# A change to a kernel

A Trainium2 kernel in raw Bass. Each change is traced through the code before it is run; then its result is given, and at the end why.

## The inputs

From the reference program:

~~~python
D_MODEL = 1024
BATCH = 1
SEQ = 256
DEPTH = 2
ATTN_HEAD_DIM = 64
ATTN_HEADS = D_MODEL // (2 * ATTN_HEAD_DIM)
ATTN_WIDTH = ATTN_HEADS * 2 * ATTN_HEAD_DIM
Q_BLOCK = 128
NUM_BUCKETS = 32
MAX_EXACT = NUM_BUCKETS // 2
MAX_DISTANCE = 128
SSD_D_INNER = 2 * D_MODEL
SSD_HEAD_DIM = 64
SSD_HEADS = SSD_D_INNER // SSD_HEAD_DIM
SSD_GROUPS = 4
SSD_D_STATE = 128
SSD_CONV = 4
SSD_CHUNK = 128
SSD_CONV_DIM = SSD_D_INNER + 2 * SSD_GROUPS * SSD_D_STATE
SSD_IN_DIM = 2 * SSD_D_INNER + 2 * SSD_GROUPS * SSD_D_STATE + SSD_HEADS
FFN_DIM = D_MODEL * 7 // 2
N_EXPERTS = 8
TOP_K = 2
NORM_EPS = 1e-6
kernel_name = "hybrid_diffattn_ssd_moe"
_drawn_inputs = setup_inputs
def setup_inputs(seed: int = 0) -> dict:
    key = jax.random.key(seed)
    ks = iter(jax.random.split(key, 40))
    n_even = (DEPTH + 1) // 2
    n_odd = DEPTH // 2
    def nrm(shape, scale):
        return jax.random.normal(next(ks), shape, jnp.float32) * scale
    def gain(shape):
        return 1.0 + nrm(shape, 0.02)
    dt0 = jnp.exp(jax.random.uniform(next(ks), (n_odd, SSD_HEADS), jnp.float32)
                  * (math.log(0.1) - math.log(0.001)) + math.log(0.001))
    dt_bias = dt0 + jnp.log(-jnp.expm1(-dt0))
    a_log = jnp.log(jax.random.uniform(next(ks), (n_odd, SSD_HEADS), jnp.float32, minval=1.0, maxval=16.0))
    return {
        "x": nrm((BATCH, SEQ, D_MODEL), 1.0),
        "rel_bias": nrm((NUM_BUCKETS, ATTN_HEADS), 0.5),
        "norm_mix": gain((DEPTH, D_MODEL)),
        "norm_ffn": gain((DEPTH, D_MODEL)),
        "attn_w_in": nrm((n_even, D_MODEL, 3 * ATTN_WIDTH), D_MODEL ** -0.5),
        "attn_q_gain": gain((n_even, ATTN_HEAD_DIM)),
        "attn_k_gain": gain((n_even, ATTN_HEAD_DIM)),
        "attn_lambda": nrm((n_even, 4, ATTN_HEAD_DIM), 0.1),
        "attn_subln": gain((n_even, 2 * ATTN_HEAD_DIM)),
        "attn_w_out": nrm((n_even, ATTN_WIDTH, D_MODEL), ATTN_WIDTH ** -0.5),
        "ffn_w_gate": nrm((n_even, D_MODEL, FFN_DIM), D_MODEL ** -0.5),
        "ffn_w_up": nrm((n_even, D_MODEL, FFN_DIM), D_MODEL ** -0.5),
        "ffn_w_down": nrm((n_even, FFN_DIM, D_MODEL), FFN_DIM ** -0.5),
        "ssd_w_in": nrm((n_odd, D_MODEL, SSD_IN_DIM), D_MODEL ** -0.5),
        "ssd_conv_w": nrm((n_odd, SSD_CONV, SSD_CONV_DIM), SSD_CONV ** -0.5),
        "ssd_conv_b": nrm((n_odd, SSD_CONV_DIM), 0.02),
        "ssd_dt_bias": dt_bias,
        "ssd_a_log": a_log,
        "ssd_d": gain((n_odd, SSD_HEADS)),
        "ssd_norm": gain((n_odd, SSD_D_INNER)),
        "ssd_w_out": nrm((n_odd, SSD_D_INNER, D_MODEL), SSD_D_INNER ** -0.5),
        "moe_router": nrm((n_odd, D_MODEL, N_EXPERTS), D_MODEL ** -0.5),
        "moe_w_gate": nrm((n_odd, N_EXPERTS, D_MODEL, FFN_DIM), D_MODEL ** -0.5),
        "moe_w_up": nrm((n_odd, N_EXPERTS, D_MODEL, FFN_DIM), D_MODEL ** -0.5),
        "moe_w_down": nrm((n_odd, N_EXPERTS, FFN_DIM, D_MODEL), FFN_DIM ** -0.5),
    }
def setup_inputs(seed=0):
    import zlib
    import numpy as np
    out = dict(_drawn_inputs(seed))
    spreads = {}
    factors = {}
    for name, (base, spread) in spreads.items():
        noise = np.random.default_rng([zlib.crc32(name.encode()), seed]).standard_normal(out[name].shape)
        drawn = base * np.exp(spread * noise) if base else spread * noise
        out[name] = __import__('jax').numpy.asarray(drawn.astype(out[name].dtype))
    for name, factor in factors.items():
        out[name] = (out[name] * factor).astype(out[name].dtype)
    return out
~~~

## The kernel

This version passes the check below. Parts that the changes do not touch are left out, as marked.

~~~python
import math
from contextlib import ExitStack
import numpy as np
import concourse.bass as bass
from concourse import mybir
F32 = mybir.dt.float32
F32R = mybir.dt.float32r
I32 = mybir.dt.int32
ALU = mybir.AluOpType
ACT = mybir.ActivationFunctionType
AX_X = mybir.AxisListType.X
P = 128
D = 1024
KD = D // P
T = 256
TT = T // P
# ... lines 17 to 21 left out
GROUPS = 4
NSTATE = 128
SH = 32
HPG = SH // GROUPS
# ... lines 26 to 38 left out
SLOT = 4096
# ... lines 40 to 47 left out
NORM_MIX, NORM_FFN, CONV_B, SSD_NORM, SUBLN, Q_GAIN, K_GAIN = 0, 16, 32, 56, 72, 73, 74
# ... lines 49 to 85 left out
class Chain:
    def __init__(self, eng, sem):
        self.eng, self.sem, self.n = eng, sem, 0
    def link(self, ins):
        self.n += 1
        ins.then_inc(self.sem, 1)
        self.eng.wait_ge(self.sem, self.n)
class Banks:
# ... lines 94 to 97 left out
    def plan(self, name, bank, tile=None):
        self.at[name] = (bank, self.count[bank], self.fulls[bank], tile)
        self.count[bank] += 1
        self.fulls[bank] += tile is None
    def claim(self, pe, name):
        b, k = self.at[name][:2]
        if k:
            pe.wait_ge(self.free[b], k)
    def finish(self, ins, name):
        assert self.at[name][3] is None
        ins.then_inc(self.full[self.at[name][0]], 1)
    def ready(self, eng, name):
        b, _, k, tile = self.at[name]
        if tile:
            self.tile_end(eng, tile)
        else:
            eng.wait_ge(self.full[b], k + 1)
    def release(self, ins, name):
        ins.then_inc(self.free[self.at[name][0]], 1)
    def released(self, eng, name):
        b, k = self.at[name][:2]
        eng.wait_ge(self.free[b], k + 1)
# ... lines 120 to 154 left out
def hybrid_trunk(nc, x, rel_bias, norm_mix, norm_ffn, attn_w_in, attn_q_gain, attn_k_gain, attn_lambda,
# ... lines 156 to 165 left out
    with ExitStack() as ctx:
        def sb(name, shape, dt=F32):
            return ctx.enter_context(nc.sbuf_tensor(name, shape, dt))
        def sem(name):
            return ctx.enter_context(nc.semaphore(name))
# ... lines 171 to 179 left out
        tables = sb("tables", [P, 768])
# ... lines 181 to 187 left out
        h2 = act_parts(0, 2, KD, T)
        in2 = [act_parts(at, 2, 4, T) for at in (4096, 0, 2048)]
        hTg = act_parts(2048, 2, KD, SLOTS)
        ehidT = act_parts(2048 + 1536, 2, 2, 4, SLOTS)
        HEAD = KD * T
        SLOT_AT = 4 * HEAD
        mem = sb("mem", [P, SLOT_AT + RING * SLOT])
        xT = mem[:, 0:HEAD].rearrange("p (k t) -> p k t", k=KD)
        hT = mem[:, HEAD:2 * HEAD].rearrange("p (k t) -> p k t", k=KD)
# ... lines 197 to 200 left out
        def carve(spec, region, at, end):
            got = []
            for shape in spec:
                n = int(np.prod(shape))
                v = region[:, at:at + n]
                if len(shape) > 1:
                    names = " ".join("abc"[:len(shape)])
                    v = v.rearrange(f"p ({names}) -> p {names}", **{"abc"[i]: s for i, s in enumerate(shape)})
                got.append(v)
                at += n
            assert at <= end, (at, end)
            return got
        LAYER = (mem, 2 * HEAD, SLOT_AT + 3 * SLOT)
        qT, kT, V, oT, bias, A, L, lam_in, st, sqb, rq = carve(
            [(HEADS, T), (HEADS, T), (TT, D), (HEADS, T), (HEADS, T), (2, 384), (2, 2 * 384), (4 * HD,), (2, 16),
# ... lines 216 to 224 stand in the diff
        hankel = slot_mem(3)[:, TT * D:SLOT].rearrange("p (h t) -> p h t", h=HEADS)
        AT = slot_mem(3)[:, 0:HEADS * 384].rearrange("p (h n) -> p h n", h=HEADS)
# ... lines 227 to 232 stand in the diff
        lg, oh, tw, rj, cj, router = carve(
            [(TT, E), (4, TT * E), (12, TT * E), (TT, JOBS + 1), (TT, JOBS + 1), (KD, E)], tables, 0, 768)
        next_token, this_token = flag[0:SLOTS, 2:3], flag[0:SLOTS, 3:4]
        next_weight, this_weight = small[0:SLOTS, 41:42], small[0:SLOTS, 42:43]
        dense_in_slot = [sum(1 for n in range(1, ND) if DENSE_SLOT[n % DENSE_RING] == s) for s in range(RING)]
        def weights_landed(eng, n, q):
            slot = DENSE_SLOT[n % DENSE_RING]
# ... lines 240 to 251 left out
        def C(name, n=P):
            a, b = CONSTS[name]
            return cst[0:n, a:b]
        bank = [ctx.enter_context(nc.psum_tensor(f"bank{b}", [P, 512], F32)) for b in range(8)]
# ... lines 256 to 261 left out
        B = Banks(full, free, dense_tile_end)
        DENSE_NORM = {("attn_out", 1): 1, ("ffn_down", NC_F - 1): 2}
        CONV_TILES = [("ssd_b", 0), ("ssd_c", 0)] + [("ssd_x", t) for t in range(4)]
        B.plan("mix", 2)
        for i in range(4):
            B.plan(("x", i), 4 + i)
        B.plan("rowsB", 4), B.plan("rowsA", 5), B.plan("dcol", 6), B.plan("ubias", 7)
        B.plan(("ms", 0), 6)
        for at in range(28):
            if at == BIAS_AT:
                for i in range(4):
                    B.plan(("bias", i), 4 + i % 2)
            if at in QK_MEAN_AT:
                for hf in range(2):
                    B.plan(("qk_ms", 2 * QK_MEAN_AT[at] + hf), 6 + hf)
            if at in SCORES_AT:
                for m in range(2):
                    B.plan(("s", SCORES_AT[at], m), 4 + m)
            if at in TURN_AT:
                B.plan(("at", TURN_AT[at]), 6)
            if at in VALUES_AT:
                B.plan(("o", VALUES_AT[at]), VALUES_BANK[VALUES_AT[at]])
            if at in O_MEAN_AT:
                B.plan(("o_ms", O_MEAN_AT[at]), 6)
            if at % 4 == 0 and at < 24:
                t = at // 4
                for hf in range(2):
                    if t < 4:
                        B.plan(("qk", 2 * t + hf), 2 * (t % 2) + hf, ("attn_k" if t % 2 else "attn_q", t // 2))
                    else:
                        B.plan(("v", 2 * t - 8 + hf), 2 * (t % 2) + hf, ("attn_v", t - 4))
        for b in range(4):
            B.plan(("attn_acc", b), b, ("attn_out", 1) if b == 3 else None)
        B.plan(("ms", 1), 0)
        for c in range(NC_F):
            for hf in range(2):
                B.plan(("g", c, hf), 4 + hf, ("ffn_gate", c)), B.plan(("u", c, hf), 6 + hf, ("ffn_up", c))
        for b in range(4):
            B.plan(("ffn_acc", b), b, ("ffn_down", NC_F - 1) if b == 3 else None)
        B.plan(("ms", 2), 0), B.plan("dt", 1), B.plan("acs", 2)
        for i in range(12):
            B.plan(("conv", i), 4 + i % 4, CONV_TILES[i // 2])
        for g in range(GROUPS):
            B.plan(("xn", g, 0), 1), B.plan(("cb", g), 0), B.plan(("xn", g, 1), 2)
# ... lines 306 to 314 stand in the diff
        for b in range(4):
            B.plan(("ssd_acc", b), b, ("ssd_out", 3) if b == 3 else None)
        B.plan(("ms", 3), 4)
        for i in range(4):
            B.plan(("xnat", i), i)
        for i in range(4):
            B.plan(("hnat", i), 4 + i)
        B.plan("logits", 0), B.plan("rank", 1), B.plan("list0", 7)
        dense_uses = list(B.count)
        J = Banks(full, free, None)
        for c in range(NC_F):
            J.plan(("g", c), c % 2), J.plan(("hidT", c), 6)
        J.plan(("gather", 0), 1), J.plan(("gather", 1), 3)
        J.plan("list", 7)
# ... lines 329 to 369 left out
        taps_done = sem("taps_done")
        z_scaled = sem("z_scaled")
        rstd_ready = sem("rstd_ready")
        h_ready = sem("h_ready")
        qk_sq, qk_rstd = sem("qk_sq"), sem("qk_rstd")
        lam_dot, lam_exp, lam_ready = sem("lam_dot"), sem("lam_exp"), sem("lam_ready")
        logit_ready, p_ready, attn_ready = sem("logit_ready"), sem("p_ready"), sem("attn_ready")
        o_sq, o_rstd, o_ready, o_hi, o_lo = sem("o_sq"), sem("o_rstd"), sem("o_ready"), sem("o_hi"), sem("o_lo")
# ... lines 378 to 385 stand in the diff
        place_ready = sem("place_ready")
        list_ready, this_ready = sem("list_ready"), sem("this_ready")
        in_h_rows, in_hrow = sem("in_h_rows"), sem("in_hrow")
        summed = sem("summed")
        hg_hi = sem("hg_hi")
        hid_hi = sem("hid_hi")
        hid_ready = sem("hid_ready")
# ... lines 393 to 408 left out
        def view(kind, s):
            by_rows = kind.endswith("out") or kind.endswith("down")
            return slot_mem(s).rearrange("p (k n) -> p k n", k=4 if by_rows else KD)
        def expert_source(kind, c, e):
            if kind == "down":
                w = moe_w_down.rearrange("o e (c k p) n -> (o e) c p k n", k=4, p=P)
                return w[bass.ds(e, 1), c].rearrange("a p k n -> (a p) k n")
            w = (moe_w_gate if kind == "gate" else moe_w_up).rearrange("o e (k p) n -> (o e) p k n", p=P)
            return w[bass.ds(e, 1), :, :, 512 * c:512 * (c + 1)].rearrange("a p k n -> (a p) k n")
# ... lines 418 to 424 left out
        def _(sp):
# ... lines 426 to 439 left out
            sp.dma_start(small[0:SH, 16:17], ssd_d[0].rearrange("(n a) -> n a", a=1)).then_inc(in_misc, 16)
            sp.dma_start(relb[0:BUCKETS, :], rel_bias).then_inc(in_misc, 16)
            sp.dma_start(onehot[:, :], hot).then_inc(in_misc, 16)
            sp.dma_start(lam_in, attn_lambda.rearrange("o a d -> o (a d)").broadcast_to([P, 4 * HD])).then_inc(in_lam, 16)
# ... lines 444 to 450 left out
            def job_tiles(e, job, first):
                for m, (kind, c) in enumerate(ET):
# ... lines 453 to 455 left out
                    elif slot == 3:
                        B.ready(sp, ("y_ms", GROUPS - 1))
                    elif slot < 3:
                        sp.wait_ge(y_ready, GROUPS)
# ... lines 460 to 472 left out
        def _(pool):
            B.released(pool, "ubias")
            pool.dma_start(scratch[:, 0:NDIST], ubias[:, :]).then_inc(in_scratch, 16)
            pool.wait_ge(in_scratch, 16)
            pool.dma_start(hankel[:, :, :],
                           bass.AP(scratch.tensor, 0, [[1, P], [512, HEADS], [1, T]])).then_inc(in_hankel, 16)
            B.released(pool, ("attn_acc", 3))
            pool.dma_start(wdt[:, :, :], W_IN[:, 2 * DI + 2 * GROUPS * NSTATE:]
                           .rearrange("(k p) n -> p k n", p=P)).then_inc(in_dt, 16)
            pool.dma_start(alog[:, 0, :], ssd_a_log[0:1, :].broadcast_to([P, SH])).then_inc(in_dt, 16)
            pool.dma_start(alog[:, 1, :], ssd_dt_bias[0:1, :].broadcast_to([P, SH])).then_inc(in_dt, 16)
            pool.dma_start(router[:, :, :], moe_router[0].rearrange("(k p) n -> p k n", p=P)).then_inc(in_router, 16)
            pool.wait_ge(in_dt, 48)
            nc.gpsimd.tensor_tensor(wdt[:, :, :], wdt[:, :, :],
                                    colB[:, NORM_MIX + KD:NORM_MIX + 2 * KD].unsqueeze(2).broadcast_to([P, KD, SH]),
                                    ALU.mult).then_inc(wdt_ready, 1)
            for c in range(NC_F):
                for hf in range(2):
                    pool.wait_ge(gate_silu_done, 2 * c + hf + 1)
                    s_ = sg[:, 2 * (c % 2) + hf, :].rearrange("p (a t) -> p a t", a=2)
                    nc.gpsimd.tensor_tensor(s_, s_, rstd[:, 0:T].unsqueeze(1).broadcast_to([P, 2, T]),
                                            ALU.mult).then_inc(gate_scaled, 1)
            def scale_z(g):
                for hf in range(2):
                    B.released(pool, ("z", g, hf))
# ... lines 498 to 503 stand in the diff
                if g >= 2:
                    B.ready(pool, ("state", g - 2))
                nc.gpsimd.tensor_tensor(xw[:, g % 2, :].rearrange("p (h d) -> p h d", d=HD),
                                        xd[:, g % 2, 0:512].rearrange("p (h d) -> p h d", d=HD),
                                        w0[:, g * HPG:(g + 1) * HPG].unsqueeze(2).broadcast_to([P, HPG, HD]),
                                        ALU.mult).then_inc(xw_ready, 1)
# ... lines 510 to 516 stand in the diff
                                            ALU.mult).then_inc(ce_ready, 1)
            scale_z(GROUPS - 1)
            for i in range(4):
                B.released(pool, ("hnat", i))
            pool.dma_start(h_rows.rearrange("(a p) n -> p a n", p=P), hnat[:, :, :]).then_inc(in_h_rows, 16)
            for i in range(4):
                B.released(pool, ("xnat", i))
            pool.dma_start(out[0].rearrange("(a p) n -> p a n", p=P), xnat[:, :, :]).then_inc(summed, 16)
            pool.wait_ge(in_h_rows, 16)
            pool.wait_ge(summed, 16)
            def add_rows(job):
# ... lines 528 to 530 left out
                pool.indirect_dma_start(out[0], bass.IndirectOffsetOnAxis(this_token, 0), ynat[0:SLOTS, :], None,
                                        compute_op=ALU.add).then_inc(summed, 16)
            def fetch_rows(job):
# ... lines 534 to 536 left out
                pool.indirect_dma_start(hrow[0:SLOTS, :], None, h_rows, bass.IndirectOffsetOnAxis(next_token, 0))\
# ... lines 538 to 556 left out
        def _(pe):
            def mm(o, lhsT, rhs, start, stop, shared=False):
                return nc.tensor.matmul(o, lhsT, rhs, start=start, stop=stop, skip_group_check=shared)
# ... lines 560 to 564 left out
            def three(o, w, a, start, stop, shared=True):
                (w_h, w_l), (a_h, a_l) = w, a
                mm(o, w_h, a_h, start, False, shared)
                mm(o, w_h, a_l, False, False, shared)
                return mm(o, w_l, a_h, False, stop, shared)
            pe.wait_ge(in_ident, 16)
            pe.wait_ge(in_mix, 16)
            B.finish(nc.tensor.transpose(bank[2][:, 0:16], rows[0:16, 1, :], cst[0:16, 0:16]), "mix")
            pe.wait_ge(in_x, 16)
            for i in range(4):
                B.claim(pe, ("x", i))
# ... lines 576 to 630 left out
            def attention(at):
# ... lines 632 to 673 left out
                if at in VALUES_AT:
                    b = VALUES_AT[at]
                    B.claim(pe, ("o", b))
                    for tt in range(TT):
                        B.released(pe, ("v", 2 * (b // 2) + tt))
                    for h in (2 * b, 2 * b + 1):
                        B.released(pe, ("at", h))
                        o = bank[VALUES_BANK[b]][:, (h % 2) * T:(h % 2 + 1) * T]
                        mm(o, V[:, 0, h * P:(h + 1) * P], AT[:, h, 0:T], True, False)
                        last = mm(o[:, P:T], V[:, 1, h * P:(h + 1) * P], AT[:, h, T:T + P], False, True)
                    B.finish(last, ("o", b))
                if at in O_MEAN_AT:
                    b = O_MEAN_AT[at]
                    B.claim(pe, ("o_ms", b))
                    pe.wait_ge(o_sq, b + 1)
                    B.finish(mm(bank[6][:, :], C("mean_v"), hT[:, 2 * b:2 * b + 2, :], True, True), ("o_ms", b))
            for t in range(6):
                tile = DT[t]
                for q in range(4):
                    attention(4 * t + q)
                    if q == 0:
                        for i in (2 * t, 2 * t + 1):
                            B.claim(pe, ("qk", i) if t < 4 else ("v", i - 8))
                    if t < 4:
                        project(tile, (2 * (t % 2), 2 * (t % 2) + 1), q, 0 if t == 0 else None)
                    else:
                        for j in range(2):
                            w = parts(tile, q, j)
                            k = 2 * q + j
                            for tt in range(TT):
                                a_h, a_l = (h2[:, part, k, tt * P:(tt + 1) * P] for part in range(2))
                                o = bank[2 * (t % 2) + tt][:, :]
                                mm(o, a_h, w[0], k == 0, False)
                                mm(o, a_l, w[0], False, False)
                                last = mm(o, a_h, w[1], False, k == KD - 1)
# ... lines 709 to 711 left out
            for tile in DT[DENSE[("ffn_gate", 0)]:DENSE[("ffn_down", NC_F - 1)] + 1]:
# ... lines 713 to 715 left out
                else:
                    b0 = 4 if kind == "ffn_gate" else 6
                    for hf in range(2):
                        B.claim(pe, (kind[4], c, hf))
# ... lines 720 to 723 left out
            def step_products():
                pe.wait_ge(wdt_ready, 1)
                B.claim(pe, "dt")
                for b in range(4):
                    B.released(pe, ("ffn_acc", b))
                for tt in range(TT):
                    for k in range(KD):
                        last = mm(bank[1][:, tt * SH:(tt + 1) * SH], xT[:, k, tt * P:(tt + 1) * P], wdt[:, k, :],
                                  k == 0, k == KD - 1)
                B.finish(last, "dt")
            def decay_products():
                B.claim(pe, "acs")
# ... lines 736 to 741 stand in the diff
                for c in range(TT):
                    B.claim(pe, ("xn", g, c))
                    for b in range(4):
                        last = nc.tensor.transpose(bank[1 + c][:, b * P:(b + 1) * P],
                                                   xsT[:, 4 * g + b, c * P:(c + 1) * P], C("ident"))
                    B.finish(last, ("xn", g, c))
                    if c == 0:
                        B.claim(pe, ("cb", g))
                        for cc in range(TT):
                            mm(bank[0][:, cc * P:(cc + 1) * P], BT[:, g, cc * P:(cc + 1) * P],
                               CT[:, g, cc * P:(cc + 1) * P], True, True)
                        B.finish(nc.tensor.transpose(bank[0][:, T:T + P], BT[:, g, 0:P], C("ident")), ("cb", g))
            for t, tile in enumerate(CONV_TILES):
# ... lines 755 to 757 left out
                for hf in range(2):
                    B.claim(pe, ("conv", 2 * t + hf))
# ... lines 760 to 766 left out
                    project(tile, banks, q, 2 if t == 0 else None)
            for g in range(GROUPS):
                if g:
                    group_inputs(g)
                for hf in range(2):
                    B.claim(pe, ("z", g, hf))
                for q in range(2):
                    project(("ssd_z", g), (0, 3), q)
# ... lines 775 to 788 stand in the diff
                B.released(pe, ("state", g))
                for half in range(2):
                    B.claim(pe, ("y", g, half))
                    pe.wait_ge(m_ready, 4 * g + 2 * half + 2)
                    pe.wait_ge(ce_ready, 2 * g + half + 1)
                    for q in range(4):
                        o = bank[1 + half][HD * (q % 2):HD * (q % 2 + 1), (q // 2) * T:(q // 2 + 1) * T]
                        ch = (4 * half + q) * HD
                        mm(o[:, 0:P], xd[:, g % 2, ch:ch + HD], dec[:, 2 * half, q * P:(q + 1) * P], True, True)
                        mm(o[:, P:T], xd[:, g % 2, 512 + ch:512 + ch + HD], dec[:, 2 * half + 1, q * P:(q + 1) * P],
                           True, False)
                        last = mm(o[:, P:T], stS[:, g % 2, ch:ch + HD], eC[:, half, q * P:(q + 1) * P], False, True)
                    B.finish(last, ("y", g, half))
            for g in range(GROUPS):
                B.claim(pe, ("y_ms", g))
                pe.wait_ge(y_sq, g + 1)
                for b in range(4):
                    last = mm(bank[4 + g][:, 0:T], C("mean_g"), zr[:, 4 * g + b, :], b == 0, b == 3)
                B.finish(last, ("y_ms", g))
            for g in range(GROUPS):
                down("ssd_acc", ("ssd_out", g), g == 0, g == 3)
            mean_square(3)
            for i in range(4):
                tt, half = i // 2, i % 2
                B.claim(pe, ("xnat", i))
                for b in range(4):
                    last = nc.tensor.transpose(bank[i][:, b * P:(b + 1) * P], xT[:, 4 * half + b, tt * P:(tt + 1) * P],
                                               C("ident"))
                B.finish(last, ("xnat", i))
            pe.wait_ge(in_router, 16)
            B.claim(pe, "logits")
            for k in range(KD):
                pe.wait_ge(h_ready, k + 1)
                for tt in range(TT):
                    last = mm(bank[0][:, tt * E:(tt + 1) * E], hT[:, k, tt * P:(tt + 1) * P], router[:, k, :],
                              k == 0 and tt == 0, k == KD - 1 and tt == TT - 1, True)
            B.finish(last, "logits")
            for i in range(4):
                tt, half = i // 2, i % 2
                B.claim(pe, ("hnat", i))
                for b in range(4):
                    last = nc.tensor.transpose(bank[4 + i][:, b * P:(b + 1) * P],
                                               hT[:, 4 * half + b, tt * P:(tt + 1) * P], C("ident"))
                B.finish(last, ("hnat", i))
            B.claim(pe, "rank")
            pe.wait_ge(sel_ready, 1)
            sel = oh[:, 2, :]
            mm(bank[1][:, 0:E], C("before"), sel[:, 0:E], True, True)
            mm(bank[1][:, E:2 * E], C("ones"), sel[:, 0:E], True, False)
            mm(bank[1][:, E:2 * E], C("before"), sel[:, E:2 * E], False, True)
            mm(bank[1][:, 2 * E:3 * E], C("ones"), sel[:, 0:E], True, False)
            B.finish(mm(bank[1][:, 2 * E:3 * E], C("ones"), sel[:, E:2 * E], False, True), "rank")
# ... lines 841 to 932 left out
        def _(act):
            chain = Chain(act, act_step)
            fn = nc.scalar.activation
# ... lines 936 to 948 left out
            def squares(n):
                for b in range(4):
                    B.released(act, (SUMMED[n], b))
                    fn(hT[:, 2 * b:2 * b + 2, :], xT[:, 2 * b:2 * b + 2, :], ACT.Square).then_inc(sq_ready, 1)
            def token_rms(n, width):
# ... lines 954 to 958 left out
                fn(rstd[:, 0:width], rstd[:, 0:width], ACT.Exp, scale=-0.5).then_inc(rstd_ready, 1)
# ... lines 960 to 980 left out
            def attention(at):
                if at in SQUARES_AT:
                    for hf in range(2):
# ... lines 984 to 987 left out
                        fn(sqb[:, hf, :].rearrange("p (a t) -> p a t", a=2), qk_at(i), ACT.Square).then_inc(qk_sq, 1)
# ... lines 989 to 994 left out
                if at in QK_MEAN_AT:
                    for hf in range(2):
# ... lines 997 to 1002 left out
                        fn(rq[:, hf, :], rq[:, hf, :], ACT.Exp, scale=-0.5).then_inc(qk_rstd, 1)
                if at in TURN_AT:
                    h = TURN_AT[at]
                    B.ready(act, ("at", h))
                    B.release(nc.scalar.copy(AT[:, h, :], bank[6][:, 0:384]), ("at", h))
                if at in SCORES_AT:
                    h = SCORES_AT[at]
                    act.wait_ge(logit_ready, h + 1)
                    for m in range(2):
                        for qb in range(2):
                            a, n = m * 384 + qb * P, P + qb * P
                            j = 2 * m + qb
                            last = fn(L[:, h % 2, a:a + n], L[:, h % 2, a:a + n], ACT.Exp,
                                      bias=st[:, h % 2, 4 + j:5 + j], accum_out=st[:, h % 2, 8 + j:9 + j])
                    last.then_inc(p_ready, 1)
                if at in VALUES_AT:
                    b = VALUES_AT[at]
                    B.ready(act, ("o", b))
                    fn(hT[:, 2 * b:2 * b + 2, :], bank[VALUES_BANK[b]][:, :], ACT.Square).then_inc(o_sq, 1)
                if at in O_MEAN_AT:
                    b = O_MEAN_AT[at]
                    B.ready(act, ("o_ms", b))
                    B.release(fn(hT[:, 2 * b:2 * b + 2, :], bank[6][:, :], ACT.Ln, bias=C("eps")), ("o_ms", b))
                    B.released(act, ("o_ms", b))
                    fn(hT[:, 2 * b:2 * b + 2, :], hT[:, 2 * b:2 * b + 2, :], ACT.Exp, scale=-0.5).then_inc(o_rstd, 1)
# ... lines 1028 to 1032 left out
            def silu_gate(c):
                for hf in range(2):
                    B.released(act, ("g", c, hf))
                    fn(sg[:, 2 * (c % 2) + hf, :], sg[:, 2 * (c % 2) + hf, :], ACT.Silu).then_inc(gate_silu_done, 1)
            def hidden_hi(c):
                for hf in range(2):
                    B.released(act, ("u", c, hf))
# ... lines 1040 to 1042 left out
            def conv_first_tap(t, halves):
                for i in halves:
                    B.released(act, ("conv", i))
                    if i >= 2:
                        act.wait_ge(conv_out, i - 1)
                    for j in range(2):
                        blk = conv_block(i) + j
                        last = fn(cvb[:, i % 2, j * T:(j + 1) * T], xr[:, i % 2, j * T:(j + 1) * T], ACT.Identity,
                                  bias=colB[:, CONV_B + blk:CONV_B + blk + 1], scale=colA[:, 72 + blk:73 + blk])
                    last.then_inc(conv_first, 1)
            def conv_silu(k):
                act.wait_ge(taps_done, k + 1)
                dest = BT if k < 2 else CT if k < 4 else xsT
                at = 2 * k - (0 if k < 2 else 4 if k < 4 else 8)
                fn(dest[:, at:at + 2, :], cvb[:, k % 2, :], ACT.Silu).then_inc(conv_out, 1)
            def ssd_decays():
                act.wait_ge(in_dt, 48)
                fn(alog[:, 0, :], alog[:, 0, :], ACT.Exp).then_inc(a_exp, 1)
                act.wait_ge(sp_abs, 1)
                chain.link(fn(dta[:, :, :], dta[:, :, :], ACT.Exp, scale=-1.0))
# ... lines 1063 to 1082 stand in the diff
                    at = 4 * g + 2 * hf
                    B.release(nc.scalar.copy(zr[:, at:at + 2, :], bank[3 * hf][:, :]), ("z", g, hf))
            def gate_silu(groups):
                for g in groups:
                    act.wait_ge(z_scaled, 2 * g + 2)
                    fn(zr[:, 4 * g:4 * g + 4, :], zr[:, 4 * g:4 * g + 4, :], ACT.Silu).then_inc(z_silu, 1)
            def gated_squares(groups):
                for g in groups:
                    act.wait_ge(gated, g + 1)
                    fn(zr[:, 4 * g:4 * g + 4, :], xsT[:, 4 * g:4 * g + 4, :], ACT.Square).then_inc(y_sq, 1)
            def y_rms(g):
# ... lines 1094 to 1096 left out
                B.release(fn(rg[:, g % 2, :], bank[4 + g][:, 0:T], ACT.Ln, bias=C("eps")), ("y_ms", g))
                B.released(act, ("y_ms", g))
                fn(rg[:, g % 2, :], rg[:, g % 2, :], ACT.Exp, scale=-0.5).then_inc(y_rstd, 1)
            def y_hi(g):
# ... lines 1101 to 1103 left out
                input_hi(("ssd_out", g), xsT[:, 4 * g:4 * g + 4, :])
            def constant_columns():
                for name, dest, src in (("rowsB", colB[:, 16:ROWS_B], bank[4][:, 16:ROWS_B]),
# ... lines 1107 to 1110 left out
                    B.release(nc.scalar.copy(dest, src), name)
            B.ready(act, "mix")
            B.release(nc.scalar.copy(colB[:, 0:16], bank[2][:, 0:16]), "mix")
            B.released(act, "mix")
# ... lines 1115 to 1117 left out
            for n, (kind, t) in enumerate(DT):
# ... lines 1119 to 1137 left out
                if before in CONV_TILES:
                    i = CONV_TILES.index(before)
                    if i == 2:
                        act.wait_ge(w0_arg, 1)
                        fn(w0, w0, ACT.Exp).then_inc(w0_ready, 1)
# ... lines 1143 to 1185 left out
                if n == 0:
                    act.wait_ge(lam_dot, 2)
                    fn(small[:, 22:24], small[:, 20:22], ACT.Exp).then_inc(lam_exp, 1)
# ... lines 1189 to 1210 left out
            fn(tw[:, 1, 0:TT], tw[:, 0, 0:TT], ACT.Exp).then_inc(top_exp, 1)
# ... lines 1212 to 1223 left out
            def job_body(job):
# ... lines 1225 to 1238 left out
                for tile in ET:
                    kind, c = tile
                    split(tile)
                    if kind == "up":
# ... lines 1243 to 1245 left out
                        fn(esg[0:SLOTS, c % 2, :], bank[c % 2][0:SLOTS, :], ACT.Silu).then_inc(free[c % 2], 1)
# ... lines 1247 to 1257 left out
        def _(dve):
            chain = Chain(dve, dve_step)
            link = chain.link
            V_ = nc.vector
            tt_, ts_, stt = V_.tensor_tensor, V_.tensor_scalar, V_.scalar_tensor_tensor
# ... lines 1263 to 1265 left out
            def bias_and_skip_tables():
                dve.wait_ge(in_const, 16)
                dve.wait_ge(in_misc, 16 * N_MISC)
                V_.memset(relb[BUCKETS:BUCKETS + 1, :], MASKED).then_inc(relb_set, 1)
                ts_(small[0:SH, 0:16], C("pair_of", SH), small[0:SH, 16:17], None, ALU.mult).then_inc(relb_set, 1)
# ... lines 1271 to 1310 left out
            def split(n, q):
# ... lines 1312 to 1320 left out
                tt_(lo, quarter(w, q), hi.bitcast(F32), ALU.subtract).then_inc(w_lo, 1)
            def input_lo(tile, src):
                place, i = row_input(tile)
                dve.wait_ge(in_hi, i + 1)
                tt_(place[:, 1], src, place[:, 0].bitcast(F32), ALU.subtract).then_inc(in_lo, 1)
            def lam():
                dve.wait_ge(lam_exp, 1)
                link(tt_(small[:, 24:25], small[:, 23:24], small[:, 22:23], ALU.subtract))
                ts_(small[:, 24:25], small[:, 24:25], -LAMBDA_INIT, None, ALU.add).then_inc(lam_ready, 1)
            def attention(at):
# ... lines 1331 to 1346 left out
                if at in SCORES_AT:
# ... lines 1348 to 1366 left out
                    ts_(s[:, 4:8], s[:, 0:4], -1.0, None, ALU.mult).then_inc(logit_ready, 1)
                if at in WEIGHTS_AT:
# ... lines 1369 to 1373 left out
                    link(V_.reciprocal(s[:, 8:12], s[:, 8:12]))
                    link(ts_(s[:, 12:14], s[:, 10:12], small[:, 24:25], None, ALU.mult))
                    for qb in range(2):
                        a, n = qb * P, P + qb * P
                        last = ts_(A[:, h % 2, a:a + n], L[:, h % 2, a:a + n], s[:, 8 + qb:9 + qb], None, ALU.mult)
                    link(last)
                    for qb in range(2):
                        a, n = qb * P, P + qb * P
                        last = stt(out=A[:, h % 2, a:a + n], in0=L[:, h % 2, 384 + a:384 + a + n],
# ... lines 1383 to 1385 left out
                if at in O_SCALE_AT:
# ... lines 1387 to 1390 left out
                    B.release(stt(out=oT[:, pair, :],
                                  in0=bank[VALUES_BANK[b]][:, :].rearrange("p (a t) -> p a t", a=2),
                                  scalar=small[:, 26:27], in1=hT[:, pair, :], op0=ALU.mult, op1=ALU.mult), ("o", b))
                    B.released(dve, ("o", b))
                    V_.tensor_copy(small[:, 31:32], small[:, 24:25]).then_inc(o_ready, 1)
                    dve.wait_ge(o_hi, b + 1)
                    place = in2[b - b % 2][:, :, 2 * (b % 2):2 * (b % 2) + 2, :]
                    tt_(place[:, 1], oT[:, pair, :], place[:, 0].bitcast(F32), ALU.subtract).then_inc(o_lo, 1)
            def gate_scale(c):
                dve.wait_ge(rstd_ready, 2)
                for hf in range(2):
                    B.ready(dve, ("g", c, hf))
                    B.release(per_token(two(sg[:, 2 * (c % 2) + hf, :]), two(bank[4 + hf][:, :])), ("g", c, hf))
            def hidden(c):
                for hf in range(2):
# ... lines 1406 to 1409 left out
                    B.release(tt_(hid[:, c % 2, 2 * hf:2 * hf + 2, :],
# ... lines 1411 to 1414 left out
            def step_sizes():
# ... lines 1416 to 1418 left out
                for c in range(TT):
                    last = stt(out=dtv[:, c, :], in0=bank[1][:, c * SH:(c + 1) * SH], scalar=rstd[:, T + c:T + c + 1],
                               in1=alog[:, 1, :], op0=ALU.mult, op1=ALU.add)
                B.release(last, "dt")
                B.released(dve, "dt")
                stt(out=dta[:, :, :], in0=dtv[:, :, :], scalar=-1.0, in1=dtv[:, :, :], op0=ALU.mult,
                    op1=ALU.max).then_inc(sp_abs, 1)
                dve.wait_ge(sp_ln, 1)
                link(stt(out=dtv[:, :, :], in0=dtv[:, :, :], scalar=0.0, in1=dta[:, :, :], op0=ALU.max, op1=ALU.add))
                dve.wait_ge(a_exp, 1)
                stt(out=da[:, :, :], in0=dtv[:, :, :], scalar=-1.0,
                    in1=alog[:, 0, :].unsqueeze(1).broadcast_to([P, TT, SH]), op0=ALU.mult,
                    op1=ALU.mult).then_inc(da_ready, 1)
            def decay_sums():
# ... lines 1433 to 1438 stand in the diff
                dve.wait_ge(rstd_ready, 3)
                B.ready(dve, ("conv", i))
                if i >= 2:
                    dve.wait_ge(taps_done, i - 1)
                B.release(per_token(two(xr[:, i % 2, :]), two(bank[4 + i % 4][:, :])), ("conv", i))
            def conv_taps(i):
                dve.wait_ge(conv_first, i + 1)
                for tap in range(3):
                    sh = 3 - tap
                    for j in range(2):
                        blk = conv_block(i) + j
                        o = cvb[:, i % 2, j * T + sh:(j + 1) * T]
                        last = stt(out=o, in0=xr[:, i % 2, j * T:(j + 1) * T - sh],
                                   scalar=colA[:, 24 * tap + blk:24 * tap + blk + 1], in1=o, op0=ALU.mult, op1=ALU.add)
                    if tap < 2:
                        link(last)
                last.then_inc(taps_done, 1)
            def core_inputs(g):
                for c in range(TT):
# ... lines 1458 to 1460 left out
                    B.release(tt_(xd[:, g % 2, c * 512:(c + 1) * 512].rearrange("p (h d) -> p h d", d=HD),
                                  bank[1 + c][:, :].rearrange("p (h d) -> p h d", d=HD),
                                  dtv[:, c, g * HPG:(g + 1) * HPG].unsqueeze(2).broadcast_to([P, HPG, HD]), ALU.mult),
                              ("xn", g, c))
                    if c == 0:
                        B.ready(dve, ("cb", g))
                        if g >= 2:
                            B.ready(dve, ("state", g - 2))
                        tt_(cbm[:, g % 2, :].rearrange("p (c l) -> p c l", l=P),
                            bank[0][:, 0:T].rearrange("p (c l) -> p c l", l=P),
# ... lines 1471 to 1499 stand in the diff
                    for j in range(2):
                        blk = 4 * g + 2 * half + j
                        last = stt(out=xsT[:, blk, :], in0=xsT[:, blk, :], scalar=dcol[:, blk:blk + 1],
                                   in1=bank[1 + half][:, j * T:(j + 1) * T], op0=ALU.mult, op1=ALU.add)
                    B.release(last, ("y", g, half))
            def gate(groups):
                for g in groups:
                    dve.wait_ge(z_silu, g + 1)
                    for half in range(2):
                        B.released(dve, ("y", g, half))
                    tt_(xsT[:, 4 * g:4 * g + 4, :], xsT[:, 4 * g:4 * g + 4, :], zr[:, 4 * g:4 * g + 4, :],
                        ALU.mult).then_inc(gated, 1)
            def ssd_norm_groups():
                for g in range(GROUPS):
                    dve.wait_ge(y_rstd, g + 1)
                    for b in range(4):
                        blk = 4 * g + b
                        last = stt(out=xsT[:, blk, :], in0=xsT[:, blk, :],
                                   scalar=colB[:, SSD_NORM + blk:SSD_NORM + blk + 1], in1=rg[:, g % 2, :],
# ... lines 1519 to 1522 left out
            def y_lo(g):
                input_lo(("ssd_out", g), xsT[:, 4 * g:4 * g + 4, :])
# ... lines 1525 to 1629 left out
            tt_(tw[:, 0, 0:TT], m2, m1, ALU.subtract).then_inc(top_diff, 1)
            tt_(sel, oh1, oh2, ALU.add).then_inc(sel_ready, 1)
# ... lines 1632 to 1645 left out
            V_.tensor_copy(flag[:, 1:2], flag[:, 0:1]).then_inc(flag_ready, 1)
# ... lines 1647 to 1673 left out
            V_.tensor_copy(cj[:, :, 0:1], C("token").unsqueeze(2)).then_inc(table_ready, 1)
            V_.memset(this_weight, 0.0).then_inc(this_ready, 1)
# ... lines 1676 to 1679 left out
            V_.tensor_copy(small[:, 31:32], small[:, 24:25]).then_inc(list_ready, 1)
            def gathered(job):
                for half in range(2):
# ... lines 1683 to 1686 left out
                    tt_(o[:, 1], bank[b][:, 0:4 * SLOTS].rearrange("p (k n) -> p k n", k=4), o[:, 0].bitcast(F32),
                        ALU.subtract).then_inc(free[b], 1)
            def take_list(job):
# ... lines 1690 to 1692 left out
                V_.tensor_copy(this_weight, next_weight).then_inc(this_ready, 1)
            def next_list(job):
# ... lines 1695 to 1697 left out
                V_.tensor_copy(next_weight, bank[7][0:SLOTS, bass.ds(job + 2, 1)]).then_inc(free[7], 1)
                job_released(dve, "list", job)
                V_.tensor_copy(small[:, 31:32], small[:, 24:25]).then_inc(list_ready, 1)
            def job_body(job):
                def split(tile):
                    w = expert_landed(dve, tile, job)
                    for q in range(4):
# ... lines 1705 to 1712 left out
                        tt_(lo, quarter(w, q), hi.bitcast(F32), ALU.subtract).then_inc(w_lo, 1)
# ... lines 1714 to 1720 left out
                def hidden_lo(c):
                    dve.wait_ge(hid_hi, job * NC_F + (c + 1))
                    tt_(ehidT[:, c % 2, 1, :, :], bank[6][:, 0:4 * SLOTS].rearrange("p (k n) -> p k n", k=4),
                        ehidT[:, c % 2, 0, :, :].bitcast(F32), ALU.subtract).then_inc(free[6], 1)
# ... lines 1725 to 1761 left out
~~~

## The check

Each version is built for the chip and then run in the instruction-level simulator with its race detector on. The run must end, and the outputs must be finite and agree with the reference within bounds. A version can fail by a data race, a semaphore race, a deadlock, NaN or inf, wrong values, a read of memory that it has not written, or a refusal by the build. The simulator fills memory that was never written with NaN and refuses most reads of bytes that still belong to an earlier tile.

## Change 1, to the kernel above

~~~diff
--- before.py
+++ after.py
@@ -216,9 +216,13 @@
              (2, 512), (2, 512)], *LAYER)
         hid, sg = carve([(2, 4 * T), (4, 512)], *LAYER)
         hid = hid.rearrange("p b (f t) -> p b f t", f=4)
-        (xsT, BT, CT, xd, xw, Bn, cbm, stS, dec, eC, cvb, wdt, dtv, dta, da, acs, w0, alog, rg) = carve(
+        (xsT, BT, CT, xd, xw, Bn, cbm, stS, dec, eC, cvb, wdt, dtv, dta, da, acs, w0, alog, rg,
+         minus_acs) = carve(
             [(16, T), (4, T), (4, T), (2, 2 * 512), (2, 512), (2, P), (2, 2 * P), (2, 512), (4, 512), (2, 512),
-             (2, 512), (KD, SH), (TT, SH), (TT, SH), (TT, SH), (TT, SH), (SH,), (2, SH), (2, T)], *LAYER)
+             (2, 512), (KD, SH), (TT, SH), (TT, SH), (TT, SH), (TT, SH), (SH,), (2, SH), (2, T), (TT, SH)],
+            *LAYER)
+        acs_rows = tables[0:SH, 448:448 + T]
+        sums = hT.rearrange("p h t -> p (h t)").rearrange("p (h t) -> p h t", h=HPG)
         zr = slot_mem(3).rearrange("p (b t) -> p b t", b=16)
         xr = dec[:, 0:2, :]
         xin = slot_mem(3)[:, 0:TT * D].rearrange("p (a b) -> p a b", a=TT)
@@ -227,6 +231,7 @@
         onehot, ubias = tables[0:BUCKETS + 1, 0:NDIST], tables[0:HEADS, 384:384 + NDIST]
         scratch = nc.dram_tensor("bias_by_distance", (HEADS, 512), F32).ap()
         h_rows = nc.dram_tensor("h_rows", (T, D), F32).ap()
+        sums_by_head = nc.dram_tensor("sums_by_head", (SH, T), F32).ap()
         xnat, hnat = carve([(TT, D), (TT, D)], mem, 2 * HEAD, SLOT_AT)
         ehid, esg, Pm, ynat = carve([(512,), (2, 512), (TT, SLOTS), (D,)], mem, 0, 2 * HEAD)
         hrow = hnat[:, 0, :]
@@ -306,9 +311,6 @@
             B.plan(("z", g, 0), 0, ("ssd_z", g)), B.plan(("z", g, 1), 3, ("ssd_z", g))
             B.plan(("state", g), 1)
             for half in range(2):
-                for c in range(TT):
-                    B.plan(("ab", g, half, c), 4 + 2 * half + c)
-            for half in range(2):
                 B.plan(("y", g, half), 1 + half)
         for g in range(GROUPS):
             B.plan(("y_ms", g), 4 + g)
@@ -378,8 +380,10 @@
         sp_abs, sp_ln, a_exp, da_ready, w0_arg, w0_ready = (sem(n) for n in (
             "sp_abs", "sp_ln", "a_exp", "da_ready", "w0_arg", "w0_ready"))
         conv_first, conv_out = sem("conv_first"), sem("conv_out")
-        xw_ready, arg1_ready, dec_ready, m_ready, ce_ready = (sem(n) for n in (
-            "xw_ready", "arg1_ready", "dec_ready", "m_ready", "ce_ready"))
+        xw_ready, dec_ready, m_ready, ce_ready = (sem(n) for n in (
+            "xw_ready", "dec_ready", "m_ready", "ce_ready"))
+        rows_of_sums, in_sums_by_head, ec_exp = (sem(n) for n in ("rows_of_sums", "in_sums_by_head", "ec_exp"))
+        in_sums = [sem(f"in_sums{half}") for half in range(2)]
         cbm_ready = sem("cbm_ready")
         z_silu, gated, y_sq, y_rstd, y_ready = (sem(n) for n in ("z_silu", "gated", "y_sq", "y_rstd", "y_ready"))
         top_diff, top_exp, sel_ready, flag_ready = (sem(n) for n in ("top_diff", "top_exp", "sel_ready", "flag_ready"))
@@ -498,6 +502,17 @@
                     z_ = zr[:, 4 * g + 2 * hf:4 * g + 2 * hf + 2, :]
                     nc.gpsimd.tensor_tensor(z_, z_, rstd[:, 0:T].unsqueeze(1).broadcast_to([P, 2, T]),
                                             ALU.mult).then_inc(z_scaled, 1)
+            def fetch_sums(g, half):
+                if g:
+                    pool.wait_ge(ec_exp, 2 * (g - 1) + half + 1)
+                pool.dma_start(sums[:, 4 * half:4 * half + 4, :],
+                               bass.AP(sums_by_head.tensor, (g * HPG + 4 * half) * T, [[0, P], [1, 4 * T]]))\
+                    .then_inc(in_sums[half], 16)
+            pool.wait_ge(rows_of_sums, 1)
+            pool.dma_start(sums_by_head, acs_rows).then_inc(in_sums_by_head, 16)
+            pool.wait_ge(in_sums_by_head, 16)
+            for half in range(2):
+                fetch_sums(0, half)
             pool.wait_ge(w0_ready, 1)
             for g in range(GROUPS):
                 B.released(pool, ("xn", g, 0))
@@ -510,7 +525,10 @@
                 if g:
                     scale_z(g - 1)
                 for half in range(2):
-                    B.released(pool, ("ab", g, half, 1))
+                    pool.wait_ge(ec_exp, 2 * g + half + 1)
+                    if g + 1 < GROUPS:
+                        pool.wait_ge(dec_ready, 4 * g + 2 * half + 2)
+                        fetch_sums(g + 1, half)
                     nc.gpsimd.tensor_tensor(eC[:, half, :].rearrange("p (h l) -> p h l", l=P),
                                             eC[:, half, :].rearrange("p (h l) -> p h l", l=P),
                                             CT[:, g, P:T].unsqueeze(1).broadcast_to([P, 4, P]),
@@ -736,6 +754,7 @@
                 pe.wait_ge(da_ready, 1)
                 for c in range(TT):
                     mm(bank[2][:, c * SH:(c + 1) * SH], C("upto"), da[:, c, :], True, True)
+                    mm(bank[2][0:SH, P + c * P:P + (c + 1) * P], da[:, c, :], C("upto"), True, True)
                 B.finish(mm(bank[2][:, 64:64 + SH], C("ones"), da[:, 0, :], True, True), "acs")
             def group_inputs(g):
                 pe.wait_ge(conv_out, 4 + 2 * g + 2)
@@ -775,14 +794,6 @@
                 B.claim(pe, ("state", g))
                 pe.wait_ge(xw_ready, g + 1)
                 B.finish(mm(bank[1][:, :], Bn[:, g % 2, :], xw[:, g % 2, :], True, True), ("state", g))
-                for half in range(2):
-                    for c in range(TT):
-                        B.claim(pe, ("ab", g, half, c))
-                        for q in range(4):
-                            h = g * HPG + 4 * half + q
-                            last = mm(bank[4 + 2 * half + c][:, q * P:(q + 1) * P],
-                                      da[:, c, h:h + 1].broadcast_to([P, P]), C("upto"), True, True)
-                        B.finish(last, ("ab", g, half, c))
                 for q in range(2, 4):
                     project(("ssd_z", g), (0, 3), q)
                 B.released(pe, ("xn", g, 1))
@@ -1063,20 +1074,24 @@
                 fn(dta[:, :, :], dta[:, :, :], ACT.Ln, bias=C("one")).then_inc(sp_ln, 1)
             def core(g):
                 B.ready(act, ("state", g))
+                if g == 0:
+                    act.wait_ge(taps_done, 12)
                 if g >= 2:
                     B.ready(act, ("y", g - 2, 1))
                 B.release(nc.scalar.copy(stS[:, g % 2, :], bank[1][:, :]), ("state", g))
                 for half in range(2):
-                    for c in range(TT):
-                        if c == 0:
-                            B.released(act, ("ab", g, half, 0))
-                        else:
-                            act.wait_ge(arg1_ready, 2 * g + half + 1)
-                        fn(dec[:, 2 * half + c, :], dec[:, 2 * half + c, :], ACT.Exp).then_inc(dec_ready, 1)
-                    B.ready(act, ("ab", g, half, 1))
+                    act.wait_ge(in_sums[half], 16 * (g + 1))
                     if g:
                         B.ready(act, ("y", g - 1, half))
-                    B.release(fn(eC[:, half, :], bank[4 + 2 * half + 1][:, :], ACT.Exp), ("ab", g, half, 1))
+                    fn(eC[:, half, :].rearrange("p (h l) -> p h l", l=P), sums[:, 4 * half:4 * half + 4, P:T],
+                       ACT.Exp).then_inc(ec_exp, 1)
+                    for c in range(TT):
+                        for q in range(4):
+                            h = g * HPG + 4 * half + q
+                            last = fn(dec[:, 2 * half + c, q * P:(q + 1) * P],
+                                      sums[:, 4 * half + q, c * P:(c + 1) * P], ACT.Exp,
+                                      bias=minus_acs[:, c, h:h + 1])
+                        last.then_inc(dec_ready, 1)
             def copy_z(g):
                 for hf in range(2):
                     B.ready(act, ("z", g, hf))
@@ -1433,6 +1448,8 @@
                 B.ready(dve, "acs")
                 link(V_.tensor_copy(acs[:, :, :], bank[2][:, 0:TT * SH].rearrange("p (c h) -> p c h", c=TT)))
                 link(tt_(w0, bank[2][:, 64:64 + SH], acs[:, 0, :], ALU.subtract))
+                V_.tensor_copy(acs_rows, bank[2][0:SH, P:P + T]).then_inc(rows_of_sums, 1)
+                link(ts_(minus_acs[:, :, :], acs[:, :, :], -1.0, None, ALU.mult))
                 B.release(V_.tensor_copy(small[:, 30:31], small[:, 24:25]), "acs")
                 V_.tensor_copy(small[:, 31:32], small[:, 24:25]).then_inc(w0_arg, 1)
             def conv_scale(i):
@@ -1471,29 +1488,14 @@
                             C("upto").unsqueeze(1).broadcast_to([P, TT, P]), ALU.mult).then_inc(cbm_ready, 1)
                         B.release(V_.tensor_copy(Bn[:, g % 2, :], bank[0][:, T:T + P]), ("cb", g))
             def core(g):
-                if g == 0:
-                    dve.wait_ge(taps_done, 12)
-                for half in range(2):
-                    for c in range(TT):
-                        B.ready(dve, ("ab", g, half, c))
-                        if g and c == 0:
-                            B.ready(dve, ("y", g - 1, half))
-                        for q in range(4):
-                            h = g * HPG + 4 * half + q
-                            last = ts_(dec[:, 2 * half + c, q * P:(q + 1) * P],
-                                       bank[4 + 2 * half + c][:, q * P:(q + 1) * P], acs[:, c, h:h + 1], 0.0,
-                                       ALU.subtract, ALU.min)
-                        if c == 0:
-                            B.release(last, ("ab", g, half, 0))
-                        else:
-                            last.then_inc(arg1_ready, 1)
                 dve.wait_ge(cbm_ready, g + 1)
                 for half in range(2):
                     for c in range(TT):
                         dve.wait_ge(dec_ready, 4 * g + 2 * half + c + 1)
                         o = dec[:, 2 * half + c, :].rearrange("p (h l) -> p h l", l=P)
-                        tt_(o, o, cbm[:, g % 2, c * P:(c + 1) * P].unsqueeze(1).broadcast_to([P, 4, P]),
-                            ALU.mult).then_inc(m_ready, 1)
+                        stt(out=o, in0=o, scalar=1.0,
+                            in1=cbm[:, g % 2, c * P:(c + 1) * P].unsqueeze(1).broadcast_to([P, 4, P]),
+                            op0=ALU.min, op1=ALU.mult).then_inc(m_ready, 1)
             def skip(g):
                 for half in range(2):
                     B.ready(dve, ("y", g, half))
~~~

### Trace

1. The hunks, in the diff's order.
- Carve: `minus_acs` (TT, SH) appended; `acs_rows` = tables[0:32, 448:704]; `sums` laid over `hT`.
- DRAM tensor `sums_by_head` (32, 256).
- Plans `("ab", g, half, c)` on banks 4..7 removed.
- `arg1_ready` dropped; `rows_of_sums`, `in_sums_by_head`, `ec_exp`, `in_sums[2]` added.
- Pool: `fetch_sums`, the DRAM store, new waits in the half loop.
- PE: two row matmuls into bank 2; sixteen matmuls per group and chunk pair removed.
- ACT `core`: Exp from `sums` with a bias; `taps_done` 12 moved here.
- DVE `decay_sums`: two new instructions; DVE `core`: subtract/min removed, min-with-1 fused into the mask multiply.

2. Does the carve still fit? LAYER spans 8192 + 3*4096 - 4096 = 16384 words if HEAD = 2048. The old list sums to 4096+1024+1024+2048+1024+256+512+1024+2048+1024+1024+256+4*64+32+64+512 = 16224. Adding 64 gives 16288, or 65152 of 65536 bytes. The assert holds.

3. Does `acs_rows` hit live data in `tables`? The router carve is the live one, because its DMA is issued before `wdt_ready`. The spacing `2048 + 1536` of `ehidT` after `hTg` suggests SLOTS = 96. Before the router come 16 + 64 + 192 + 4*(JOBS+1) words. With 8 experts JOBS is 24, so the router ends at 436, below 448. `ubias` covers 384 and up, but the pool passes `pool.wait_ge(in_scratch, 16)` before `wdt_ready`, which PE awaits before the products that DVE copies. The line that sets JOBS is left out; the range has 12 words to spare.

4. Is bank 2 written legally? `acs` uses columns 0:64 and 64:96; the new outputs are 128:256 and 256:384 on partitions 0:32. Each is a single matmul with start True, so clearing bits loses no partial sum. lhsT is `da[:, c, :]` [128, 32] and rhs `upto` [128, 128], giving out[h, l] = sum over k of da[k, h]*upto[k, l], the transpose of the existing sums. Row h, column c*128+l is therefore acs[l, c, h].

5. Is the bank released before the row copy has read it? The copy increments `rows_of_sums`. Then `link(ts_(minus_acs...))` waits for a later instruction on the same DVE queue, and the release comes after that. The Trainium skill states VectorE is strict FIFO, and the DRAIN keeps a following op from starting until the pipe is empty. The linked copy of `acs` before it also orders the read by `minus_acs`. ACT sees `minus_acs` through `w0_arg`, which is incremented last and awaited in CONV_TILES index 2, before `core(0)`.

6. Who else uses `hT` while it holds `sums`? Its earlier use is the squares for mean square 2. `rstd` from that feeds the step sizes through `scalar=rstd[:, T + c:T + c + 1]`, thence `da`, the row matmuls, `rows_of_sums`, the store and only then `fetch_sums`. So the earlier PE reads have ended. The next squares, n = 3, come on ACT after ssd_acc, which follows every `core`. No overlap of lifetimes remains.

7. Are the DMAs ordered and counted? The store waits `rows_of_sums` 1, and the fetches wait `in_sums_by_head` 16; the skill's rule that a dependent DMA needs the completion semaphore is met. Fetch offset (8g + 4 half)*256 selects four heads: g=0 half=0 gives 0, g=1 half=1 gives 3072 (head 12), g=3 half=1 gives 7168 (head 28), ending at 8192. Each partition reads 1024 words by a step-0 source, which may repeat. Destination is [128, 4, 256] while the source pattern is [128, 1024]; counts agree, and whether the builder balances those shapes is not shown.

8. Can a fetch overwrite `sums` under ACT? Before fetch(g+1, half), pool waits `ec_exp` 2g+half+1 and `dec_ready` 4g+2half+2. For g=0 half=0 these are 1 and 2: the eC Exp and both dec blocks of that half. For g=2 half=1 they are 6 and 12. At g=3 no fetch is issued. Each `in_sums[half]` has one DMA in flight, since the next follows ACT's use of the previous; ACT waits 16, 32, 48, 64.

9. Do the removed waits leave `dec` or `eC` exposed? The old DVE write awaited y(g-1, half); ACT now does so before both eC and dec. y finished means PE has consumed dec, eC and thus `m_ready` and `ce_ready`. `xr = dec[:, 0:2]` is guarded by `taps_done` 12 on ACT. DVE still awaits each `dec_ready` before its in-place product: 4g+2half+c+1, last 16.

10. Can the engines deadlock? ACT core(g) needs state(g), which needs xw from pool, issued before the pool's half loop; and `in_sums` for g, fetched in loop g-1. Pool at half 0 of groups 0 to 2 waits for dec of half 0, which for g > 0 also needs y(g-1, 0). PE y(g-1) needs `ce_ready`, produced in loop g-1 after that loop's waits. `scale_z(g-1)` stands where it did, before a wait on core(g). No cycle appears.

11. What of banks 4..7? With ab gone, `y_ms` claims after the conv releases by count; `Banks.plan` recomputes counts, including `dense_uses`. The bank's previous reader is the conv scale, released long before.

12. Does the exponent overflow? Above the diagonal, sums[l] - acs[s] with l < s is positive. dt0 reaches 0.1, a reaches 16, and unit noise raises softplus, so a head with about 0.7 per step reaches nearly 90 over 127 steps. Among 32 heads some probably exceed 88, so Exp yields inf in `dec`. Formerly the min with 0 came before Exp. Now `op0=ALU.min` with 1.0 turns inf into 1 before the multiply by the masked zero, so 0*inf never forms. Legal entries below the diagonal are at most 1 save for rounding. No reader other than that DVE instruction touches `dec` before the clamp. The values stay finite downstream; inf itself exists in SBUF in between.

13. Operand legality: DVE reads one PSUM tensor in the row copy; the fused op has two SBUF inputs both starting at partition 0; ACT bias is a [128, 1] SBUF column.

14. Weighing: no ordering hole or miscount stands. The riskiest new access is the unclamped Exp into `dec`, closed for the result by `op0=ALU.min, op1=ALU.mult`; a check on intermediates for inf would catch it, and the shape pairing in step 7 is a smaller doubt. The forecast is a pass.

Verdict before the run: it passes the check (chance of passing: 67 in 100).

### Result

The version produced NaN or inf.

~~~text
NonfiniteError: dt.float32@mem_set+3584:[[36864, 128], [1, 128]]_acted has 1230 nonfinite elements, 7.50732421875%
~~~

## Trying a fix

Step 12 found this overflow and wrongly excused the inf: the check refuses it. `mem_set+3584` is `sums[:, 6, 0:128]`, 1230 of its 16384 `_acted` elements are nonfinite, before `ALU.min` can act. The argument needs clamping before Exp; Relu does that on ScalarE without restoring the banks.

~~~diff
--- before.py
+++ after.py
@@ -1090,7 +1090,9 @@
                             h = g * HPG + 4 * half + q
                             last = fn(dec[:, 2 * half + c, q * P:(q + 1) * P],
-                                      sums[:, 4 * half + q, c * P:(c + 1) * P], ACT.Exp,
-                                      bias=minus_acs[:, c, h:h + 1])
-                        last.then_inc(dec_ready, 1)
+                                      sums[:, 4 * half + q, c * P:(c + 1) * P], ACT.Relu,
+                                      bias=acs[:, c, h:h + 1], scale=-1.0)
+                        chain.link(last)
+                        fn(dec[:, 2 * half + c, :], dec[:, 2 * half + c, :], ACT.Exp,
+                           scale=-1.0).then_inc(dec_ready, 1)
             def copy_z(g):
                 for hf in range(2):
~~~

Relu of `acs` minus `sums` is never negative, so Exp with scale -1.0 stays in 0 to 1 and equals the old clamp. `chain.link` orders the in-place Exp, and `dec_ready` still counts one per block. `acs` is visible through `w0_arg`. The unused `minus_acs` write stays. Remaining risks are the 16 added `act_step` counts and a fault in later groups that the early stop hid; both look small. Chance of passing: 85 in 100.

The patched version passed the check.

The run confirms that with the argument clamped no activation result is refused; the patched version was not run on a chip. The patch removes the inf itself rather than hiding it; by the code, the masked products are zero with or without the patch. The order of `core(0)` after the wait on `w0_arg` is in lines left out, but printed lines order `acs` as well: its link precedes `rows_of_sums`, and ACT waits for `in_sums[half]`. The patch gives up the Exp per head and chunk straight from `sums`: ScalarE now makes a second pass over `dec` and waits on itself 16 times. The `ALU.min` with 1.0 and the `minus_acs` write are left over. No run tested those leftovers alone.

## Why change 1 failed

The check judges each activation's own result, so a later clamp or mask cannot excuse an inf; the rule comes from the stated check and the message. Before the change, `ALU.subtract, ALU.min)` with 0.0 as its second scalar bounded the argument ahead of `Exp`; without it, arguments of entries that the mask removes are positive and some overflow.

On a chip (not run) the code points to no harm: `min` with 1.0 turns inf into 1 before the zero of the mask multiplies it, and only that instruction reads `dec` before the clamp.

The trace in hindsight. Step 12 closed its own finding with `op0=ALU.min`. That assumed only outputs are judged for finiteness. The list of failures names "NaN or inf" without limiting it to the outputs. Step 14 even named a check on intermediates, yet ranked it as a mere risk and forecast a pass.

The doubt about shape pairing in step 7 did not stop the build: the failing run reached this activation, and the patched version still waits on `in_sums[half]` and reads `sums`.

Step 5 overstates the DRAIN. The Trainium skill (VectorE: DVE Perf Modes) says that a next op that is not held starts earlier, so that step can rest only on the strict FIFO and the linked wait. This did not cause the failure.

To carry over. Under a check that refuses nonfinite intermediate results, each activation's own result must be finite, masked entries included. When a change moves a clamp from before an exponential to after it, make sure that the argument cannot overflow at those entries, since the check fires before the clamp or the mask.
